# A change to a kernel

A Trainium2 kernel in raw Bass. Each change is traced through the code before it is run; then its result is given, and at the end why.

## The inputs

From the reference program:

~~~python
D_MODEL = 1024
BATCH = 1
SEQ = 256
DEPTH = 1
SSM_WIDTH = D_MODEL // 2
SSM_GROUP = 16
SSM_GROUPS = SSM_WIDTH // SSM_GROUP
SSM_STATE = 64
DT_MIN = 1e-3
DT_MAX = 1e-1
ATTN_HEADS = 8
HEAD_DIM = 64
ATTN_WIDTH = ATTN_HEADS * HEAD_DIM
MOBA_BLOCK = 256
MOBA_TOPK = 3
Q_CHUNK = 64
ROPE_THETA = 500000.0
ROT_DIM = HEAD_DIM // 4
IN_WIDTH = SSM_WIDTH + 3 * ATTN_WIDTH + 2 * D_MODEL
N_EXPERTS = 32
TOP_K = 4
D_FF = D_MODEL
SWIGLU_LIMIT = 7.0
SWIGLU_ALPHA = 1.702
EXPERT_ROWS = 256
RMS_EPS = 1e-5
kernel_name = 'hybrid_s5_moba_moe_block'
_drawn_inputs = setup_inputs
def setup_inputs(seed: int = 0) -> dict:
    key = jax.random.key(seed)
    ks = jax.random.split(key, 32)
    f32 = jnp.float32
    L, D, G, P, C = DEPTH, D_MODEL, SSM_GROUPS, SSM_STATE, SSM_GROUP
    def nrm(k, shape, scale):
        return jax.random.normal(k, shape, f32) * scale
    u01 = jax.random.uniform(ks[8], (L, G), f32)
    return {
        'x': nrm(ks[0], (BATCH, SEQ, D), 1.0),
        'c': nrm(ks[1], (BATCH, D), 1.0),
        'w_ada': nrm(ks[2], (L, D, 6 * D), D ** -0.5),
        'b_ada': nrm(ks[3], (L, 6 * D), 0.01),
        'g_mix': 1.0 + nrm(ks[4], (L, D), 0.01),
        'w_in': nrm(ks[5], (L, D, IN_WIDTH), D ** -0.5),
        'ssm_a_re': -0.5 + nrm(ks[6], (L, G, P), 0.01),
        'ssm_a_im': math.pi * jnp.arange(P, dtype=f32) + nrm(ks[7], (L, G, P), 0.01),
        'ssm_log_dt': math.log(DT_MIN) + u01 * (math.log(DT_MAX) - math.log(DT_MIN)),
        'ssm_b_re': nrm(ks[9], (L, G, P, C), (2 * C) ** -0.5),
        'ssm_b_im': nrm(ks[10], (L, G, P, C), (2 * C) ** -0.5),
        'ssm_c_re': nrm(ks[11], (L, G, C, P), (2 * P) ** -0.5),
        'ssm_c_im': nrm(ks[12], (L, G, C, P), (2 * P) ** -0.5),
        'ssm_d': nrm(ks[13], (L, SSM_WIDTH), 1.0),
        'w_glu': nrm(ks[14], (L, SSM_WIDTH, 2 * D), SSM_WIDTH ** -0.5),
        'w_attn_o': nrm(ks[15], (L, ATTN_WIDTH, D), ATTN_WIDTH ** -0.5),
        'w_out': nrm(ks[16], (L, D, D), D ** -0.5),
        'g_ffn': 1.0 + nrm(ks[17], (L, D), 0.01),
        'w_router': nrm(ks[18], (L, D, N_EXPERTS), D ** -0.5),
        'b_router': nrm(ks[19], (L, N_EXPERTS), 0.01),
        'w_gu': nrm(ks[20], (L, N_EXPERTS, D, 2 * D_FF), D ** -0.5),
        'b_gu': nrm(ks[21], (L, N_EXPERTS, 2 * D_FF), 0.01),
        'w_down': nrm(ks[22], (L, N_EXPERTS, D_FF, D), D_FF ** -0.5),
        'b_down': nrm(ks[23], (L, N_EXPERTS, D), 0.01),
        'g_final': 1.0 + nrm(ks[24], (D,), 0.01),
    }
def setup_inputs(seed=0):
    import zlib
    import numpy as np
    out = dict(_drawn_inputs(seed))
    spreads = {}
    factors = {'g_mix': 6.193,
     'ssm_a_re': 64.0,
     'ssm_log_dt': 20.947,
     'ssm_b_re': 22.472,
     'ssm_b_im': 32.195,
     'ssm_c_re': 25.152,
     'ssm_c_im': 22.018,
     'b_gu': 40.565,
     'b_down': 56.534,
     'g_final': 33.396,
     'ssm_a_im': 5.989,
     'g_ffn': 6.719,
     'b_router': 6.316}
    for name, (base, spread) in spreads.items():
        noise = np.random.default_rng([zlib.crc32(name.encode()), seed]).standard_normal(out[name].shape)
        drawn = base * np.exp(spread * noise) if base else spread * noise
        out[name] = jnp.asarray(drawn.astype(out[name].dtype))
    for name, factor in factors.items():
        out[name] = (out[name] * factor).astype(out[name].dtype)
    return out
~~~

## The kernel

This version passes the check below. Parts that the changes do not touch are left out, as marked.

~~~python
from contextlib import ExitStack
import numpy as np
import concourse.bass as bass
from concourse import mybir
F32 = mybir.dt.float32
I32 = mybir.dt.int32
ALU = mybir.AluOpType
ACT = mybir.ActivationFunctionType
AX = mybir.AxisListType
P = 128
D = 1024
T = 256
TT = T // P
KD = D // P
W = D // 2
KW = W // P
HEADS, HD = 8, 64
G, N, C = 32, 64, 16
ST = G * N // P
EXPERTS, TOPK = 32, 4
CAP = 64
OVER = 15
ITEMS = EXPERTS + OVER
# ... lines 24 to 29 left out
HALF = HD // 8
TWO_PI = 2.0 * np.pi
ROUND = 1.5 * 2.0 ** 23
C_ID, C_COS, C_SIN, C_ROT, C_TRI, C_CAUSAL = 0, 128, 384, 640, 768, 896
C_SLOT, C_TRI32, C_ID32, C_Q, C_E, C_MB, C_MC = 1280, 1344, 1376, 1408, 1424, 1425, 1427
C_ALL = 1429
BF16 = mybir.dt.bfloat16
R_C, R_GMIX, R_GFFN, R_ADA, R_D, R_ALL = 0, 8, 16, 24, 72, 76
SH1, SC1, GT1, SH2, SC2, GT2 = (8 * j for j in range(6))
# ... lines 39 to 44 left out
    turned = (p % HD < 2 * HALF)[:, None]
# ... lines 46 to 65 left out
def build(nc, x, c, w_ada, b_ada, g_mix, w_in, a_re, a_im, log_dt, b_re, b_im, c_re, c_im, ssm_d,
# ... lines 67 to 74 left out
    x_tok = sb("x_tok", [P, TT, D])
    xn_tok = sb("xn_tok", [P, TT, D])
    hT = sb("hT", [P, KD, T])
    cst = sb("cst", [P, C_ALL])
    ones = sb("ones", [P, P])
    cols = sb("cols", [P, R_ALL])
    mod = sb("mod", [P, 6 * KD])
    scale1 = sb("scale1", [P, KD])
    scale2 = sb("scale2", [P, KD])
    cond = sb("cond", [P, KD])
    condb = sb("condb", [P, KD, 32])
    stat = sb("stat", [P, 4, TT])
    ident = cst[:, C_ID:C_ID + P]
    zone = sb("zone", [P, 19456])
# ... lines 89 to 95 left out
    uT = cut(KW * T).rearrange("p (m t) -> p m t", m=KW)
# ... lines 97 to 103 left out
    BT = cut(2 * KW * P).rearrange("p (r m n) -> p r m n", r=2, m=KW)
    CT = cut(2 * KW * P).rearrange("p (r m n) -> p r m n", r=2, m=KW)
    gates = z.rearrange("p b r n -> p (b r n)")
    gate_mix, gate_ffn = gates[:, 0:D], gates[:, D:2 * D]
    xs = sb("xs", [P, 2, 2, 512])
    tmp = sb("tmp", [P, 2, 512])
    ptmp = sb("ptmp", [P, 512])
    modrow = (ptmp[:, :], tmp[:, 0, :], tmp[:, 1, :])
    gluT = ecos.rearrange("p s t -> p (s t)")[:, 0:KW * T].rearrange("p (m t) -> p m t", m=KW)
# ... lines 113 to 122 left out
    b_in = kT.rearrange("p m t -> p (m t)")[:, 0:512].rearrange("p (r s c) -> p r s c", r=2, s=ST)
    c_in = oT.rearrange("p m t -> p (m t)")[:, 0:512].rearrange("p (r m n) -> p r m n", r=2, m=KW)
# ... lines 125 to 127 left out
    Bblk = blk[:, 0:1024].rearrange("p (r s q c) -> p r s q c", r=2, s=ST, q=2)
    Cblk = blk[:, 1024:2048].rearrange("p (r m q n) -> p r m q n", r=2, m=KW, q=2)
    at[0] = 0
    acc = cut(TT * D).rearrange("p (i n) -> p i n", i=TT)
# ... lines 132 to 139 left out
    hotb = cut(CAP)
    bgu_rows = cut(2 * D)
    bdn_rows = cut(D)
    gfin = cut(D)
    xpart = cut(3 * TT * D // 2).bitcast(BF16).rearrange("p (c i d) -> p c i d", c=3, i=TT)
    wr = cut(KD * EXPERTS).rearrange("p (k e) -> p k e", k=KD)
    rowT = cut(2 * T).rearrange("p (j t) -> p j t", j=2)
# ... lines 147 to 149 left out
    top = cut(TT * 8).rearrange("p (i n) -> p i n", i=TT)
# ... lines 151 to 156 stand in the diff
    wI = sb("wI", [P, TT, COLS])
    itab = sb("itab", [1, 48], I32)
    icnt = sb("icnt", [1, 2], I32)
# ... lines 160 to 166 stand in the diff
        sc_up sc_read negmax expd probs probsT_up probsT_sb o_up o_sb mod2_up mod2_sb row_up row_sb y_skip gelu
        sig_ga sig_gb a_up sigb_set ya_set yb_up yb_used merged out_up x1 sq2 xn2 x2T_up h2_sb logit_up
        logit_sb top_set ex_set sel_set pos_up pos_sb rT_up rT_sb extra_set cum_up hot_set item_up item_sb zeroed
# ... lines 170 to 176 stand in the diff
        def link(ins):
            count[0] += 1
            ins.then_inc(s, 1)
            eng.wait_ge(s, count[0])
# ... lines 181 to 213 left out
    PIECE_ADA1, PIECE_IN, PIECE_ADA2, PIECE_GLU, PIECE_AO, PIECE_OUT = 0, 8, 24, 40, 44, 46
# ... lines 215 to 221 stand in the diff
        @block.sync
        def _(sp):
            sp.dma_start(rows[R_C:R_C + KD, :], c.rearrange("a (k p) -> (a k) p", p=P)).then_inc(S["rows_in"], 16)
            sp.dma_start(rows[R_GMIX:R_GMIX + KD, :], g_mix.rearrange("a (k p) -> (a k) p", p=P)).then_inc(S["rows_in"], 16)
# ... lines 226 to 236 stand in the diff
                gu = w_gu[0, bass.ds(e, 1)].rearrange("e (k p) n -> p (e k) n", p=P)
                dn = w_down[0, bass.ds(e, 1)].rearrange("e (k p) n -> p (e k) n", p=P)
                for j in range(SLOTS):
                    sp.wait_ge(w_used, item * SLOTS + (PRE + j - SLOTS + 1))
# ... lines 241 to 245 left out
            count = sp.value_load(icnt[0:1, 0:1], min_val=EXPERTS, max_val=ITEMS)
# ... lines 247 to 250 left out
            for i in range(TT):
                sp.wait_ge(S["fin_out"], i + 1)
                sp.dma_start(out[0, P * i:P * i + P, :], x_tok[:, i, :]).then_inc(S["out_stored"], 16)
            sp.wait_ge(S["out_stored"], 16 * TT)
        @block.tensor
        def _(pe):
            mm = nc.tensor.matmul
# ... lines 258 to 264 stand in the diff
                for k in ks:
# ... lines 266 to 283 left out
            for k in range(KD):
                for i in range(TT):
                    last = nc.tensor.transpose(ps[:, k // 2, (k % 2) * T + P * i:(k % 2) * T + P * i + P],
# ... lines 287 to 308 stand in the diff
                w = slot(n, 4)
                b = 2 * (g % 2)
                if h == 0:
                    if g < 2:
                        pe.wait_ge(S["h_sb"], KD)
# ... lines 314 to 338 left out
            def c_x(j):
                pe.wait_ge(S["xs_set"], j + 1)
                if j == 0:
                    pe.wait_ge(S["CT1_sb"], 1)
                if j % 2 == 0 and j >= 2:
                    pe.wait_ge(S["y_skip"], j // 2)
                for q in range(2):
                    s = 2 * j + q
                    m, a = s // 4, 32 * (s % 4)
                    for r in range(2):
# ... lines 349 to 356 stand in the diff
                else:
# ... lines 358 to 372 left out
            def weigh(h):
# ... lines 374 to 379 left out
                mm(ps[a:a + HD, 7, 0:T], v_tok[:, 0, HD * h:HD * h + HD], probT[:, 0:T], start=True, stop=False,
                   skip_group_check=True)
                mm(ps[a:a + HD, 7, P:T], v_tok[:, 1, HD * h:HD * h + HD], probT[:, T:3 * P], start=False, stop=True,
                   skip_group_check=True).then_inc(S["o_up"], 1)
            for n in range(16):
# ... lines 385 to 422 stand in the diff
                                  start=(kk == 0 and m % 2 == 0), stop=(kk == KW - 1), skip_group_check=True)
                last.then_inc(w_used, 1)
            for n in range(2):
# ... lines 426 to 428 left out
                for kk in range(KW):
                    for m in range(4):
# ... lines 431 to 436 stand in the diff
                    if i == 0:
                        take(PIECE_OUT + n)
# ... lines 439 to 444 stand in the diff
                            last = mm(ps[:, 4 + 2 * i + h, :], mergedT[:, k, P * i:P * i + P], w[:, kk, 512 * h:512 * h + 512],
                                      start=(k == 0), stop=(k == KD - 1))
                    if i == TT - 1:
# ... lines 448 to 468 stand in the diff
            pe.wait_ge(S["ones_set"], 1)
            pe.wait_ge(S["x1"], TT)
# ... lines 471 to 482 left out
            mm(ps[0:EXPERTS, 6, 1:2], cst[0:EXPERTS, C_TRI32:C_TRI32 + EXPERTS], chunk[:, 3:4], start=True, stop=True,
               skip_group_check=True)
# ... lines 485 to 495 stand in the diff
                    t = P * i + a
                    mm(ps[a:a + CAP, 4, 48 * i:48 * i + ITEMS], rowT[:, 0, t:t + CAP], hot[:, 0, 0:ITEMS], start=True, stop=False,
                       skip_group_check=True)
                    mm(ps[a:a + CAP, 4, 48 * i:48 * i + ITEMS], ones[:, 0:CAP], hot[:, 1, 0:ITEMS], start=False, stop=True,
                       skip_group_check=True)
                    mm(ps[a:a + CAP, 5, 48 * i:48 * i + ITEMS], rowT[:, 1, t:t + CAP], hot[:, 0, 0:ITEMS], start=True, stop=True,
                       skip_group_check=True)
            mm(ps[0:1, 6, 8:8 + ITEMS], cst[:, C_E:C_E + 1], hot[:, 0, 0:ITEMS], start=True, stop=True,
               skip_group_check=True).then_inc(S["item_up"], 1)
            def gather():
                for f in range(KD):
                    for i in range(TT):
                        for c in range(3):
                            last = mm(ps[:, 2, CAP * f:CAP * f + CAP], xpart[:, c, i, P * f:P * f + P], pick[:, i, :],
                                      start=(i == 0 and c == 0), stop=(i == TT - 1 and c == 2), skip_group_check=True)
# ... lines 511 to 517 stand in the diff
            count = pe.value_load(icnt[0:1, 0:1], min_val=EXPERTS, max_val=ITEMS)
# ... lines 519 to 533 left out
            def item(i):
# ... lines 535 to 540 left out
                for j in range(GU_PIECES):
                    pe.wait_ge(arrived[slot_of[j]], i * 16 + 16 * (round_of[j] + 1))
                    w = slot(PRE + j, 1)
                    for b in range(2):
                        for h in range(2):
                            last = mm(ps[CAP * h:CAP * h + CAP, b, :], hg[:, j, :],
                                      w[:, 0, D * b + 512 * h:D * b + 512 * h + 512],
                                      start=False, stop=(j == GU_PIECES - 1), skip_group_check=True)
                    last.then_inc(w_used, 1)
# ... lines 550 to 555 stand in the diff
                last.then_inc(S["actT_up"], 1)
                pe.wait_ge(S["actT_sb"], i + 1)
                for j in range(DN_PIECES):
                    pe.wait_ge(arrived[slot_of[GU_PIECES + j]], i * 16 + 16 * (round_of[GU_PIECES + j] + 1))
                    w = slot(PRE + GU_PIECES + j, 2)
                    for kk in range(2):
# ... lines 562 to 568 stand in the diff
            with pe.If(count > EXPERTS):
# ... lines 570 to 574 left out
        def _(act):
            link = linker(act, S["lnA"])
            act.dma_start(are[:, :], a_re[0].rearrange("(s q) p -> s (q p)", q=2)).then_inc(S["ssm_in"], 16)
            act.dma_start(aim[:, :], a_im[0].rearrange("(s q) p -> s (q p)", q=2)).then_inc(S["ssm_in"], 16)
# ... lines 579 to 587 stand in the diff
            nc.scalar.activation(sprow[:, 0, :], sprow[:, 5, :], ACT.Exp).then_inc(S["mag_set"], 1)
            act.wait_ge(S["angle_set"], 1)
            nc.scalar.activation(sprow[:, 2, :], sprow[:, 6, :], ACT.Sin).then_inc(S["trig_set"], 1)
            nc.scalar.activation(sprow[:, 7, :], sprow[:, 6, :], ACT.Sin, scale=0.5).then_inc(S["trig_set"], 1)
            act.wait_ge(S["x_in"], 16)
            act.wait_ge(S["lnD"], 1)
            for i in range(TT):
                link(nc.scalar.activation(hT[:, 4 * i:4 * i + 4, :].rearrange("p k t -> p (k t)"), x_tok[:, i, :], ACT.Square,
                                          accum_out=stat[:, 0, i:i + 1]))
            nc.scalar.activation(stat[:, 1, :], stat[:, 0, :], ACT.Sqrt, bias=stat[:, 3, 0:1], scale=1.0 / D).then_inc(S["sq1"], 1)
# ... lines 598 to 616 stand in the diff
                    last = nc.scalar.activation(prob[:, a:b], prob[:, a:b], ACT.Exp, bias=mx[:, h % 2, j:j + 1],
                                                scale=HD ** -0.5, accum_out=mx[:, h % 2, 2 + j:3 + j])
# ... lines 619 to 623 left out
                nc.scalar.copy(oT[a:a + HD, h // 2, :], ps[a:a + HD, 7, 0:T]).then_inc(S["o_sb"], 1)
            for g, dst in enumerate((qT, kT, uT, v_tok, gaT[:, 0:4, :], gaT[:, 4:8, :], gbT[:, 0:4, :], gbT[:, 4:8, :])):
# ... lines 626 to 643 stand in the diff
                nc.scalar.activation(sigb, ps[:, 4 * h + 2:4 * h + 4, :].rearrange("p b (m t) -> p (b m) t", t=T), ACT.Sigmoid).then_inc(S["sigb_set"], 1)
            act.wait_ge(S["merged"], 2)
            act.dma_start(wr[:, :, :], w_router[0].rearrange("(k p) e -> p k e", p=P)).then_inc(S["late_in"], 16)
            act.dma_start(brt[:, :], b_router.to_broadcast([P, EXPERTS])).then_inc(S["late_in"], 16)
            act.wait_ge(S["zeroed"], 1)
            act.dma_start(bgu_rows[0:EXPERTS, :], b_gu[0]).then_inc(S["late_in"], 16)
            act.dma_start(bdn_rows[0:EXPERTS, :], b_down[0]).then_inc(S["late_in"], 16)
# ... lines 651 to 666 stand in the diff
                nc.scalar.copy(xpart[:, 1, i], gate_rest[:, i, :]).then_inc(S["xm_set"], 1)
# ... lines 668 to 679 stand in the diff
                act.wait_ge(S["pwT_up"], i + 1)
                nc.scalar.copy(pickwT.rearrange("p h t -> p (h t)"), ps[:, 5, :]).then_inc(S["pwT_sb"], 1)
# ... lines 682 to 691 left out
            with act.If(count > EXPERTS):
                with act.Fori(EXPERTS, ITEMS) as i:
                    with act.If(i < count):
# ... lines 695 to 701 stand in the diff
                nc.scalar.activation(stat[:, 1, i:i + 1], stat[:, 0, i:i + 1], ACT.Sqrt, bias=stat[:, 3, 0:1], scale=1.0 / D).then_inc(S["sq3"], 1)
        @block.gpsimd
        def _(pool):
# ... lines 705 to 715 left out
            for j in range(8):
# ... lines 717 to 731 left out
                nc.gpsimd.tensor_tensor(xi, xi, t, ALU.add).then_inc(S["xs_set"], 1)
                pool.wait_ge(S["xs_set"], j + 1)
            pool.wait_ge(S["merged"], 2)
# ... lines 735 to 740 stand in the diff
        @block.vector
        def _(dve):
# ... lines 743 to 756 left out
            def mod_group(ap, n):
                return ap[:, 2 * KD * n:2 * KD * (n + 1)].rearrange("p (j c) -> p c j", j=4)
            def modT(bank):
                return ps[:, bank, :].rearrange("p (c j r) -> p c j r", c=4, j=4)[:, :, :, 0]
# ... lines 761 to 796 left out
            for i in range(TT):
                V.tensor_scalar(xn_tok[:, i, :], x_tok[:, i, :], stat[:, 2, i:i + 1], None, ALU.mult).then_inc(S["xn1"], 1)
# ... lines 799 to 804 stand in the diff
            ci = sprm[:, 4, :].unsqueeze(2).to_broadcast([P, ST, C])
            t0 = tmp[:, 0, 0:256].rearrange("p (s c) -> p s c", s=ST)
# ... lines 807 to 815 left out
            last.then_inc(S["Bblk_set"], 1)
            for r in range(2):
                for q in range(2):
                    last = V.tensor_scalar(Cblk[:, r, :, q, :], c_in[:, r], cst[:, C_MC + q:C_MC + q + 1], None, ALU.mult)
# ... lines 820 to 834 stand in the diff
                for m in range(KW):
                    t = tmp[:, m % 2, 0:T]
# ... lines 837 to 857 left out
                V.tensor_tensor(zz[0], br, cs, ALU.mult).then_inc(S["turn"], 1)
                V.tensor_tensor(tz[0], bi, sn, ALU.mult).then_inc(S["turn"], 1)
                V.tensor_tensor(zz[1], bi, cs, ALU.mult).then_inc(S["turn"], 1)
# ... lines 861 to 863 left out
                V.tensor_tensor(zz[0], zz[0], tz[0], ALU.add).then_inc(S["turned"], 1)
                V.tensor_tensor(zz[1], zz[1], tz[1], ALU.subtract).then_inc(S["turned"], 1)
# ... lines 866 to 876 left out
                V.tensor_reduce(mx[:, b, 0:1], prob[:, 0:P], AX.X, ALU.max).then_inc(S["row_max"], 1)
                V.tensor_reduce(mx[:, b, 1:2], prob[:, P:3 * P], AX.X, ALU.max).then_inc(S["row_max"], 1)
# ... lines 879 to 882 left out
                V.tensor_scalar(prob[:, 0:P], prob[:, 0:P], mx[:, b, 2:3], None, ALU.mult).then_inc(S["probs_half"], 1)
# ... lines 884 to 886 left out
            def skip(m):
                dve.wait_ge(S["xs_read"], 2 * m + 2)
                V.scalar_tensor_tensor(uT[:, m, :], uT[:, m, :], cols[:, R_D + m:R_D + m + 1],
                                       ps[:, 6, (m % 2) * T:(m % 2) * T + T], ALU.mult, ALU.add).then_inc(S["y_skip"], 1)
# ... lines 891 to 902 left out
            for h in range(HEADS):
# ... lines 904 to 913 stand in the diff
                if n == 1:
                    link(last)
            last.then_inc(S["mod2_sb"], 1)
            dve.wait_ge(S["mod2_sb"], 1)
# ... lines 918 to 924 left out
            for h in range(2):
# ... lines 926 to 929 left out
                V.tensor_tensor(ybT[:, m4, :], ps[:, 2 * h:2 * h + 2, :].rearrange("p b (m t) -> p (b m) t", t=T),
# ... lines 931 to 943 stand in the diff
# ... lines 944 to 948 left out
                V.tensor_tensor(x_tok[:, i, :], x_tok[:, i, :], scr, ALU.add).then_inc(S["x1"], 1)
                dve.wait_ge(S["x1"], i + 1)
                dve.wait_ge(S["sq2"], i + 1)
# ... lines 952 to 957 stand in the diff
                dve.wait_ge(S["logit_up"], i + 1)
                link(V.tensor_tensor(lg[:, i, :], ps[:, 4 + i, 0:EXPERTS], brt[:, :], ALU.add))
# ... lines 960 to 968 left out
                V.tensor_tensor(sel[:, i, :], sel[:, i, :], eq[:, i, :], ALU.add).then_inc(S["sel_set"], 1)
# ... lines 970 to 972 left out
# ... lines 973 to 980 stand in the diff
            link(V.tensor_copy(chunk[:, 0:1], ps[0:EXPERTS, 6, 0:1]))
# ... lines 982 to 988 stand in the diff
            link(V.tensor_tensor(chunk[:, 5:6], chunk[:, 4:5], chunk[:, 3:4], ALU.subtract))
            iq = cst[0:EXPERTS, C_Q:C_Q + OVER]
# ... lines 991 to 994 left out
# ... lines 995 to 1001 stand in the diff
            slots = cst[:, C_SLOT:C_SLOT + CAP]
# ... lines 1003 to 1011 left out
            def expert_of(i):
                V.tensor_copy(hotb, hot[:, 0, bass.ds(i, 1)].to_broadcast([P, CAP])).then_inc(S["hotb_set"], 1)
            def modulated(done):
                dve.wait_ge(S["hg_up"], done)
                V.tensor_tensor(hg, ps[:, 2, :].rearrange("p (f s) -> p f s", f=KD),
                                scale2[:, :].unsqueeze(2).to_broadcast([P, KD, CAP]), ALU.mult).then_inc(S["hg_half"], 1)
                dve.wait_ge(S["hg_half"], done)
# ... lines 1019 to 1025 stand in the diff
                dve.wait_ge(S["pwT_up"], i)
# ... lines 1027 to 1031 left out
            def add_item(i):
                for t in range(TT):
                    for h in range(2):
                        dve.wait_ge(S["comb_up"], i * 4 + (2 * t + h + 1))
                        V.tensor_tensor(acc[:, t, 512 * h:512 * h + 512], acc[:, t, 512 * h:512 * h + 512], ps[:, 6 + h, :],
                                        ALU.add).then_inc(S["comb_add"], 1)
            def item(i):
# ... lines 1039 to 1045 left out
                V.tensor_tensor(gate, gate, sig, ALU.mult).then_inc(S["gate_s"], 1)
# ... lines 1047 to 1055 stand in the diff
                with dve.Fori(EXPERTS, ITEMS) as i:
# ... lines 1057 to 1067 stand in the diff
                V.scalar_tensor_tensor(x_tok[:, i, :], x_tok[:, i, :], stat[:, 2, i:i + 1], gfin, ALU.mult, ALU.mult).then_inc(S["fin_out"], 1)
# ... lines 1069 to 1083 left out
~~~

## The check

Each version is built for the chip and then run in the instruction-level simulator with its race detector on. The run must end, and the outputs must be finite and agree with the reference within bounds. A version can fail by a data race, a semaphore race, a deadlock, NaN or inf, wrong values, a read of memory that it has not written, or a refusal by the build. The simulator fills memory that was never written with NaN and refuses most reads of bytes that still belong to an earlier tile.

## Change 1, to the kernel above

~~~diff
--- before.py
+++ after.py
@@ -151,6 +151,7 @@
     rs = cut(TT * 4).rearrange("p (i n) -> p i n", i=TT)
     chunk = cut(8)[0:EXPERTS, :]
     assert at[0] <= 4096 * 2 + 1024 * 5 + 2048
+    squares = tmp.rearrange("p r n -> p (r n)")
     gate_rest = zone[:, 0:TT * D].rearrange("p (i d) -> p i d", i=TT)
     hot = sb("hot", [P, 3, 48])
     posI = sb("posI", [P, TT, COLS])
@@ -160,7 +161,7 @@
     ps = ctx.enter_context(nc.psum_tensor("ps", [P, 8, 512], F32))
     arrived = [sem(f"arrived{s}") for s in range(SLOTS)]
     w_used = sem("w_used")
-    names = """x_in const_in rows_in ssm_in bc_in late_in out_stored
+    names = """x_in ident_in const_in rows_in ssm_in bc_in late_in out_stored
         ones_set cols_up cols_sb cond_set ssm_rows sprm_up sprm_sb Bblk_set Cblk0_set Cblk1_set
         BT_up CT0_up CT1_up BT_sb CT0_sb CT1_sb phases mod_up modrow_sb modT_up mod1_sb sq1 xn1 xT_up h_sb
         proj_up proj_sb bu_up bu_read scanned z_read xs_set xs_read rot_up rot_read rope_set
@@ -170,7 +171,7 @@
         hotb_set bias_up acc_set pick_set hg_up hg_sb gu_up gated sig_set act_set y_sb pickw_set pwT_up
         pwT_sb actT_up actT_sb comb_up comb_add ysb_zero exp_end fin sq3 fin_out
         dt_set mag_set trig_set lrdt_set angle_set phase_lo pick_half pickw_half hg_half gates_up up_c gate_s xh_set xr_set xm_set x_split
-        scale1_set turn turned row_max probs_half sqsum2 sqsum3 acc_half lnD lnA lnP cond_half""".split()
+        ffn_gated x_but_last scale1_set turn turned row_max probs_half sqsum2 sqsum3 acc_half lnD lnA lnP cond_half""".split()
     S = {n: sem(n) for n in names}
     def linker(eng, s):
         count = [0]
@@ -215,7 +216,6 @@
     GU_PIECES, DN_PIECES = 8, 4
     slot_of = [(PRE + j) % SLOTS for j in range(SLOTS)]
     round_of = [(PRE + j) // SLOTS for j in range(SLOTS)]
-    BIAS_BANKS = ((0, 1), (7, 2))
     def slot(n, k):
         return ring[:, n % SLOTS, :].rearrange("p (k n) -> p k n", k=k)
     with nc.Block() as block:
@@ -226,11 +226,13 @@
             sp.dma_start(rows[R_GFFN:R_GFFN + KD, :], g_ffn.rearrange("a (k p) -> (a k) p", p=P)).then_inc(S["rows_in"], 16)
             sp.dma_start(rows[R_ADA:R_ADA + 6 * KD, :], b_ada.rearrange("a (k p) -> (a k) p", p=P)).then_inc(S["rows_in"], 16)
             sp.dma_start(rows[R_D:R_D + KW, :], ssm_d.rearrange("a (k p) -> (a k) p", p=P)).then_inc(S["rows_in"], 16)
-            sp.dma_start(cst[:, :], const).then_inc(S["const_in"], 16)
+            sp.dma_start(ident, const[:, C_ID:C_ID + P]).then_inc(S["ident_in"], 16)
             for n, src in enumerate(pieces):
                 if n >= SLOTS:
                     sp.wait_ge(w_used, n - SLOTS + 1)
                 sp.dma_start(slot(n, src.shape[1]), src).then_inc(arrived[n % SLOTS], 16)
+                if n == KD:
+                    sp.dma_start(cst[:, P:], const[:, P:]).then_inc(S["const_in"], 16)
                 if n == 3:
                     sp.dma_start(x_tok[:, :, :], x[0].rearrange("(i p) d -> p i d", p=P)).then_inc(S["x_in"], 16)
             def expert_load(item, e):
@@ -258,7 +260,7 @@
             def take(n):
                 pe.wait_ge(arrived[n % SLOTS], 16 * (n // SLOTS + 1))
             pe.wait_ge(S["rows_in"], 80)
-            pe.wait_ge(S["const_in"], 16)
+            pe.wait_ge(S["ident_in"], 16)
             nc.tensor.transpose(ps[:, 7, 0:R_ALL], rows[:, :], cst[0:R_ALL, C_ID:C_ID + R_ALL]).then_inc(S["cols_up"], 1)
             pe.wait_ge(S["cond_set"], 1)
             def modulation_products(first, bank, ks):
@@ -287,22 +289,7 @@
                                                xn_tok[:, i, P * k:P * k + P], ident)
             last.then_inc(S["xT_up"], 1)
             modulation_products(PIECE_ADA1, 5, range(6, 8))
-            pe.wait_ge(S["Bblk_set"], 1)
-            pe.wait_ge(S["sprm_sb"], 1)
-            for r in range(2):
-                for m in range(KW):
-                    last = nc.tensor.transpose(ps[:, 6 + r, P * m:P * m + P],
-                                               Bblk[:, r, 4 * m:4 * m + 4].rearrange("p s q c -> p (s q c)"), ident)
-            last.then_inc(S["BT_up"], 1)
             modulation_columns(5, 0)
-            for r in range(2):
-                pe.wait_ge(S[f"Cblk{r}_set"], 1)
-                if r == 1:
-                    pe.wait_ge(S["BT_sb"], 1)
-                for m in range(KW):
-                    last = nc.tensor.transpose(ps[:, 4 + 2 * r, P * m:P * m + P],
-                                               Cblk[:, r, m].rearrange("p q n -> p (q n)"), ident)
-                last.then_inc(S[f"CT{r}_up"], 1)
             def proj(g, h):
                 n = PIECE_IN + 2 * g + h
                 take(n)
@@ -349,8 +336,25 @@
                         last = mm(ps[a:a + 32, 6, (m % 2) * T:(m % 2) * T + T], CT[:, r, m, a:a + 32],
                                   xs[:, j % 2, r, T * q:T * q + T], start=(r == 0), stop=(r == 1), skip_group_check=True)
                 last.then_inc(S["xs_read"], 1)
+            def b_and_c():
+                pe.wait_ge(S["Bblk_set"], 1)
+                pe.wait_ge(S["sprm_sb"], 1)
+                for r in range(2):
+                    for m in range(KW):
+                        last = nc.tensor.transpose(ps[:, 6 + r, P * m:P * m + P],
+                                                   Bblk[:, r, 4 * m:4 * m + 4].rearrange("p s q c -> p (s q c)"), ident)
+                last.then_inc(S["BT_up"], 1)
+                for r in range(2):
+                    pe.wait_ge(S[f"Cblk{r}_set"], 1)
+                    if r == 1:
+                        pe.wait_ge(S["BT_sb"], 1)
+                    for m in range(KW):
+                        last = nc.tensor.transpose(ps[:, 4 + 2 * r, P * m:P * m + P],
+                                                   Cblk[:, r, m].rearrange("p q n -> p (q n)"), ident)
+                    last.then_inc(S[f"CT{r}_up"], 1)
             def rotate(src, n):
                 pe.wait_ge(S["proj_sb"], 1 + n)
+                pe.wait_ge(S["const_in"], 16)
                 if n == 0:
                     pe.wait_ge(S["CT0_sb"], 1)
                     pe.wait_ge(S["mod1_sb"], 1)
@@ -385,38 +389,39 @@
                 if n >= 8:
                     scores(n - 8)
                 proj(n // 2, n % 2)
+                if n == 1:
+                    b_and_c()
                 if n == 2:
                     rotate(qT, 0)
                 if n == 4:
                     rotate(kT, 1)
                 if 6 <= n < 14:
                     b_u(n - 6)
-                if n >= 10:
-                    c_x(n - 10)
+                if n >= 8:
+                    c_x(n - 8)
                 if n >= 8:
                     weigh(n - 8)
             pe.wait_ge(S["proj_sb"], 7)
             modulation_products(PIECE_ADA2, 0, range(KD))
-            c_x(6)
             modulation_columns(0, 1)
-            c_x(7)
             modulation_products(PIECE_ADA2 + KD, 1, range(KD))
             modulation_columns(1, 2)
-            pe.wait_ge(S["mod2_sb"], 1)
-            pe.wait_ge(S["proj_sb"], 8)
-            for j, t in enumerate((GT1, GT2)):
-                for k in range(KD):
-                    b = (2, 0)[j] + k // 4
-                    last = mm(ps[:, b, P * (k % 4):P * (k % 4) + P], mod[:, t + k:t + k + 1].to_broadcast([P, P]), ident,
-                              start=True, stop=True, skip_group_check=True)
-                last.then_inc(S["row_up"], 1)
             for n, b in enumerate((0, 2, 4, 6)):
                 take(PIECE_GLU + n)
                 w = slot(PIECE_GLU + n, 4)
                 if n == 0:
-                    pe.wait_ge(S["row_sb"], 2)
+                    pe.wait_ge(S["mod2_sb"], 1)
+                    pe.wait_ge(S["proj_sb"], 8)
                     pe.wait_ge(S["gelu"], 1)
                     pe.wait_ge(S["o_sb"], HEADS)
+                if n == 2:
+                    for j, t in enumerate((GT1, GT2)):
+                        for k in range(KD):
+                            bank = 4 + 2 * j + k // 4
+                            last = mm(ps[:, bank, P * (k % 4):P * (k % 4) + P], mod[:, t + k:t + k + 1].to_broadcast([P, P]), ident,
+                                      start=True, stop=True, skip_group_check=True)
+                        last.then_inc(S["row_up"], 1)
+                    pe.wait_ge(S["row_sb"], 2)
                 for kk in range(KW):
                     for m in range(4):
                         last = mm(ps[:, b + m // 2, (m % 2) * T:(m % 2) * T + T], w[:, kk, P * m:P * m + P], gluT[:, kk, :],
@@ -431,6 +436,22 @@
                         last = mm(ps[:, 2 * n + m // 2, (m % 2) * T:(m % 2) * T + T], w[:, kk, P * m:P * m + P], oT[:, kk, :],
                                   start=(kk == 0 and m % 2 == 0), stop=(kk == KW - 1), skip_group_check=True)
                 last.then_inc(w_used, 1)
+            def router_columns(i):
+                pe.wait_ge(S["xn2"], i + 1)
+                pe.wait_ge(S["yb_used"], 2)
+                for k in range(KD):
+                    last = nc.tensor.transpose(ps[:, 2 * i + k // 4, P * (k % 4):P * (k % 4) + P], xn_tok[:, i, P * k:P * k + P], ident)
+                last.then_inc(S["x2T_up"], 1)
+            def router(i):
+                pe.wait_ge(S["x1"], 1)
+                pe.wait_ge(S["late_in"], 80)
+                pe.wait_ge(S["h2_sb"], KD * (i + 1))
+                for k in range(KD):
+                    for h in range(2):
+                        a = P * i + CAP * h
+                        last = mm(ps[CAP * h:CAP * h + CAP, 4 + i, 0:EXPERTS], hT[:, k, a:a + CAP], wr[:, k, :],
+                                  start=(k == 0), stop=(k == KD - 1), skip_group_check=True)
+                last.then_inc(S["logit_up"], 1)
             for i in range(TT):
                 for n in range(4):
                     w = slot(PIECE_OUT + n, 2)
@@ -439,6 +460,8 @@
                         if n == 0:
                             pe.wait_ge(S["ya_set"], 2)
                         pe.wait_ge(S["merged"], 1 if n < 2 else 2)
+                    if i == 1 and n == 2:
+                        router_columns(0)
                     for kk in range(2):
                         k = 2 * n + kk
                         for h in range(2):
@@ -448,21 +471,9 @@
                         last.then_inc(w_used, 1)
                 if i == 0:
                     last.then_inc(S["out_up"], 1)
-            pe.wait_ge(S["yb_used"], 2)
-            pe.wait_ge(S["x1"], 1)
-            pe.wait_ge(S["late_in"], 80)
-            for i in range(TT):
-                pe.wait_ge(S["xn2"], i + 1)
-                for k in range(KD):
-                    last = nc.tensor.transpose(ps[:, 2 * i + k // 4, P * (k % 4):P * (k % 4) + P], xn_tok[:, i, P * k:P * k + P], ident)
-                last.then_inc(S["x2T_up"], 1)
-                pe.wait_ge(S["h2_sb"], KD * (i + 1))
-                for k in range(KD):
-                    for h in range(2):
-                        a = P * i + CAP * h
-                        last = mm(ps[CAP * h:CAP * h + CAP, 4 + i, 0:EXPERTS], hT[:, k, a:a + CAP], wr[:, k, :],
-                                  start=(k == 0), stop=(k == KD - 1), skip_group_check=True)
-                last.then_inc(S["logit_up"], 1)
+            router(0)
+            router_columns(1)
+            router(1)
             sel = rt[:, 0]
             tri = cst[:, C_TRI:C_TRI + P]
             pe.wait_ge(S["sel_set"], TT)
@@ -485,11 +496,6 @@
             mm(ps[0:1, 6, 2:3], ones[0:EXPERTS, 0:1], chunk[:, 3:4], start=True, stop=True,
                skip_group_check=True).then_inc(S["cum_up"], 1)
             pe.wait_ge(S["rT_sb"], 1)
-            for i in range(TT):
-                for h in range(2):
-                    last = mm(ps[:, BIAS_BANKS[i][h], :], rowT[:, 1, P * i:P * i + P], bdn_rows[:, 512 * h:512 * h + 512],
-                              start=True, stop=True)
-                last.then_inc(S["bias_up"], 1)
             pe.wait_ge(S["hot_set"], 1)
             for i in range(TT):
                 for a in (0, CAP):
@@ -511,7 +517,6 @@
                 last.then_inc(S["hg_up"], 1)
             pe.wait_ge(S["pick_set"], 1)
             pe.wait_ge(S["x_split"], TT)
-            pe.wait_ge(S["acc_set"], 2)
             gather()
             pe.wait_ge(S["ysb_zero"], 1)
             pe.wait_ge(S["item_sb"], 4)
@@ -550,6 +555,9 @@
                 pe.wait_ge(S["pick_set"], i + 2)
                 gather()
                 combine(i)
+                for h in range(2):
+                    mm(ps[CAP * h:CAP * h + CAP, 3, :], hotb, bdn_rows[:, 512 * h:512 * h + 512],
+                       start=True, stop=False, skip_group_check=True)
                 pe.wait_ge(S["act_set"], i + 1)
                 for j in range(4):
                     last = nc.tensor.transpose(ps[:, 4, P * j:P * j + P], act_[:, P * j:P * j + P], ident)
@@ -562,7 +570,7 @@
                         k = 2 * j + kk
                         for h in range(2):
                             last = mm(ps[CAP * h:CAP * h + CAP, 3, :], actT[:, k % 4, k // 4, :], w[:, kk, 512 * h:512 * h + 512],
-                                      start=(k == 0), stop=(k == KD - 1), skip_group_check=True)
+                                      start=False, stop=(k == KD - 1), skip_group_check=True)
                     last.then_inc(w_used, 1)
             with pe.Fori(0, EXPERTS) as i:
                 item(i)
@@ -579,9 +587,6 @@
             act.dma_start(ldt[:, :], log_dt.rearrange("a (s q) -> (a s) q", q=2)).then_inc(S["ssm_in"], 16)
             act.wait_ge(S["cols_sb"], 1)
             nc.scalar.activation(cond[:, :], cols[:, R_C:R_C + KD], ACT.Sigmoid).then_inc(S["cond_half"], 1)
-            for r, (b, cc) in enumerate(((b_re, c_re), (b_im, c_im))):
-                act.dma_start(b_in[:, r], b[0].rearrange("(s q) p c -> (q p) s c", q=2)).then_inc(S["bc_in"], 16)
-                act.dma_start(c_in[:, r], cc[0].rearrange("(m g) c p -> (g c) m p", m=KW)).then_inc(S["bc_in"], 16)
             act.wait_ge(S["ssm_in"], 48)
             nc.scalar.activation(ldt[:, :], ldt[:, :], ACT.Exp).then_inc(S["dt_set"], 1)
             act.wait_ge(S["lrdt_set"], 1)
@@ -598,19 +603,16 @@
             def row_copy(n):
                 act.wait_ge(w_used, (KD, PIECE_ADA2 + KD, PIECE_ADA2 + 2 * KD)[n])
                 nc.scalar.copy(modrow[n], ps[:, (5, 0, 1)[n], :]).then_inc(S["modrow_sb"], 1)
-            act.wait_ge(S["BT_up"], 1)
-            nc.scalar.copy(BT[:, :, :, :].rearrange("p r m n -> p (r m n)"), ps[:, 6:8, :].rearrange("p b n -> p (b n)")).then_inc(S["BT_sb"], 1)
             row_copy(0)
+            for r, (b, cc) in enumerate(((b_re, c_re), (b_im, c_im))):
+                act.dma_start(b_in[:, r], b[0].rearrange("(s q) p c -> (q p) s c", q=2)).then_inc(S["bc_in"], 16)
+                act.dma_start(c_in[:, r], cc[0].rearrange("(m g) c p -> (g c) m p", m=KW)).then_inc(S["bc_in"], 16)
             act.wait_ge(S["mod1_sb"], 1)
             act.wait_ge(S["scale1_set"], 1)
             act.wait_ge(S["xT_up"], 1)
             for k in range(KD // 2, KD):
                 nc.scalar.activation(hT[:, k, :], ps[:, k // 2, (k % 2) * T:(k % 2) * T + T], ACT.Identity,
                                      bias=mod[:, SH1 + k:SH1 + k + 1], scale=scale1[:, k:k + 1]).then_inc(S["h_sb"], 1)
-            for r in range(2):
-                act.wait_ge(S[f"CT{r}_up"], 1)
-                nc.scalar.activation(CT[:, r].rearrange("p m n -> p (m n)"), ps[:, 4 + 2 * r, :], ACT.Copy,
-                                     scale=(1.0 if r == 0 else -1.0)).then_inc(S[f"CT{r}_sb"], 1)
             def head(h):
                 act.wait_ge(S["negmax"], h + 1)
                 for j, (a, b) in enumerate(((0, P), (P, 3 * P))):
@@ -626,18 +628,26 @@
                 act.wait_ge(w_used, PIECE_IN + 2 * g + 2)
                 nc.scalar.copy(dst, ps[:, 2 * (g % 2):2 * (g % 2) + 2, :].rearrange(
                     "p b (m t) -> p (b m) t", t=dst.shape[2])).then_inc(S["proj_sb"], 1)
+                if g == 0:
+                    act.wait_ge(S["BT_up"], 1)
+                    nc.scalar.copy(BT[:, :, :, :].rearrange("p r m n -> p (r m n)"), ps[:, 6:8, :].rearrange("p b n -> p (b n)")).then_inc(S["BT_sb"], 1)
+                    for r in range(2):
+                        act.wait_ge(S[f"CT{r}_up"], 1)
+                        nc.scalar.activation(CT[:, r].rearrange("p m n -> p (m n)"), ps[:, 4 + 2 * r, :], ACT.Copy,
+                                             scale=(1.0 if r == 0 else -1.0)).then_inc(S[f"CT{r}_sb"], 1)
                 if g >= 3 and g < 7:
                     head(2 * g - 6), head(2 * g - 5)
+            act.wait_ge(S["y_skip"], KW)
+            nc.scalar.activation(gluT, uT, ACT.Gelu_apprx_tanh).then_inc(S["gelu"], 1)
             row_copy(1)
             row_copy(2)
-            for j, dst in enumerate((gate_mix, gate_ffn)):
-                act.wait_ge(S["row_up"], j + 1)
-                nc.scalar.copy(dst[:, :], ps[:, (2, 0)[j]:(2, 0)[j] + 2, :].rearrange("p b n -> p (b n)")).then_inc(S["row_sb"], 1)
-            act.wait_ge(S["y_skip"], KW)
-            nc.scalar.activation(gluT, uT, ACT.Gelu_apprx_tanh).then_inc(S["gelu"], 1)
             nc.scalar.activation(gaT, gaT, ACT.Sigmoid).then_inc(S["sig_ga"], 1)
             nc.scalar.activation(gbT, gbT, ACT.Sigmoid).then_inc(S["sig_gb"], 1)
             for h in range(2):
+                if h == 1:
+                    for j, dst in enumerate((gate_mix, gate_ffn)):
+                        act.wait_ge(S["row_up"], j + 1)
+                        nc.scalar.copy(dst[:, :], ps[:, 4 + 2 * j:6 + 2 * j, :].rearrange("p b n -> p (b n)")).then_inc(S["row_sb"], 1)
                 act.wait_ge(w_used, PIECE_GLU + 2 * h + 2)
                 if h == 1:
                     act.wait_ge(S["ya_set"], 1)
@@ -651,16 +661,15 @@
             act.dma_start(gfin, g_final.rearrange("(a d) -> a d", a=1).to_broadcast([P, D])).then_inc(S["late_in"], 16)
             for i in range(TT):
                 act.wait_ge(S["x1"], i + 1)
-                nc.scalar.activation(hT[:, 4 * i:4 * i + 4, :].rearrange("p k t -> p (k t)"), x_tok[:, i, :], ACT.Square,
-                                     accum_out=stat[:, 0, i:i + 1]).then_inc(S["sqsum2"], 1)
+                nc.scalar.activation(squares, x_tok[:, i, :], ACT.Square, accum_out=stat[:, 0, i:i + 1]).then_inc(S["sqsum2"], 1)
                 act.wait_ge(S["sqsum2"], i + 1)
                 nc.scalar.activation(stat[:, 1, i:i + 1], stat[:, 0, i:i + 1], ACT.Sqrt, bias=stat[:, 3, 0:1], scale=1.0 / D).then_inc(S["sq2"], 1)
-            for i in range(TT):
                 act.wait_ge(S["x2T_up"], i + 1)
-                for k in range(KD):
+                for k in range(i * KD // 2, KD):
                     nc.scalar.activation(hT[:, k, P * i:P * i + P], ps[:, 2 * i + k // 4, P * (k % 4):P * (k % 4) + P], ACT.Identity,
                                          bias=mod[:, SH2 + k:SH2 + k + 1], scale=scale2[:, k:k + 1]).then_inc(S["h2_sb"], 1)
                 nc.scalar.copy(xpart[:, 0, i], xn_tok[:, i, :]).then_inc(S["xh_set"], 1)
+            for i in range(TT):
                 act.wait_ge(S["top_set"], i + 1)
                 nc.scalar.activation(rt[:, 3, i, :], lg[:, i, :], ACT.Exp, bias=rs[:, i, 0:1]).then_inc(S["ex_set"], 1)
                 act.wait_ge(S["xr_set"], i + 1)
@@ -668,12 +677,6 @@
             act.wait_ge(S["rT_up"], 1)
             act.wait_ge(S["zeroed"], 1)
             nc.scalar.copy(rowT[0:EXPERTS, :, :].rearrange("p j t -> p (j t)"), ps[0:EXPERTS, 3, :]).then_inc(S["rT_sb"], 1)
-            act.wait_ge(S["x_split"], TT)
-            for i in range(TT):
-                act.wait_ge(S["bias_up"], i + 1)
-                for h in range(2):
-                    last = nc.scalar.copy(acc[:, i, 512 * h:512 * h + 512], ps[:, BIAS_BANKS[i][h], :])
-                    last.then_inc(S["acc_half" if h == 0 else "acc_set"], 1)
             act.wait_ge(S["item_sb"], 4)
             count = act.value_load(icnt[0:1, 0:1], min_val=EXPERTS, max_val=ITEMS)
             def combine_copies(i):
@@ -695,7 +698,7 @@
                         item(i)
             combine_copies(count)
             for i in range(TT):
-                act.wait_ge(S["fin"], i + 1)
+                act.wait_ge(S["fin"], 2 * i + 2)
                 nc.scalar.activation(xn_tok[:, i, :], x_tok[:, i, :], ACT.Square,
                                      accum_out=stat[:, 0, i:i + 1]).then_inc(S["sqsum3"], 1)
                 act.wait_ge(S["sqsum3"], i + 1)
@@ -735,6 +738,13 @@
             for dst in (bgu_rows, bdn_rows):
                 link(nc.gpsimd.memset(dst, 0.0))
             nc.gpsimd.memset(rowT, 0.0).then_inc(S["zeroed"], 1)
+            for i in range(TT):
+                pool.wait_ge(S["xh_set"], i + 1)
+                nc.gpsimd.tensor_tensor(gate_rest[:, i, :], xn_tok[:, i, :], xpart[:, 0, i], ALU.subtract).then_inc(S["xr_set"], 1)
+                pool.wait_ge(S["xm_set"], i + 1)
+                nc.gpsimd.tensor_tensor(xpart[:, 2, i], gate_rest[:, i, :], xpart[:, 1, i], ALU.subtract).then_inc(S["x_split"], 1)
+                pool.wait_ge(S["x_split"], i + 1)
+            link(nc.gpsimd.memset(acc, 0.0))
             pool.wait_ge(w_used, PRE)
             link(nc.gpsimd.memset(pickw, 0.0))
             nc.gpsimd.memset(ysb, 0.0).then_inc(S["ysb_zero"], 1)
@@ -799,6 +809,15 @@
             dve.wait_ge(S["sprm_up"], 1)
             V.tensor_copy(sprm[:, :, :].rearrange("p j s -> p (j s)"), ps[:, 6, 0:5 * ST]).then_inc(S["sprm_sb"], 1)
             dve.wait_ge(S["sprm_sb"], 1)
+            dve.wait_ge(S["modT_up"], 1)
+            V.tensor_tensor(mod_group(mod, 0), modT(5), mod_group(cols[:, R_ADA:R_ADA + 6 * KD], 0), ALU.add).then_inc(S["mod1_sb"], 1)
+            dve.wait_ge(S["mod1_sb"], 1)
+            V.scalar_tensor_tensor(scale1[:, :], mod[:, SC1:SC1 + KD], 1.0, cols[:, R_GMIX:R_GMIX + KD], ALU.add, ALU.mult).then_inc(S["scale1_set"], 1)
+            dve.wait_ge(S["scale1_set"], 1)
+            dve.wait_ge(S["xT_up"], 1)
+            for k in range(KD // 2):
+                V.tensor_scalar(hT[:, k, :], ps[:, k // 2, (k % 2) * T:(k % 2) * T + T], scale1[:, k:k + 1],
+                                mod[:, SH1 + k:SH1 + k + 1], ALU.mult, ALU.add).then_inc(S["h_sb"], 1)
             dve.wait_ge(S["bc_in"], 64)
             dve.wait_ge(S["const_in"], 16)
             cr = sprm[:, 3, :].unsqueeze(2).to_broadcast([P, ST, C])
@@ -820,15 +839,6 @@
                     if q == 0:
                         link(last)
                 last.then_inc(S[f"Cblk{r}_set"], 1)
-            dve.wait_ge(S["modT_up"], 1)
-            V.tensor_tensor(mod_group(mod, 0), modT(5), mod_group(cols[:, R_ADA:R_ADA + 6 * KD], 0), ALU.add).then_inc(S["mod1_sb"], 1)
-            dve.wait_ge(S["mod1_sb"], 1)
-            V.scalar_tensor_tensor(scale1[:, :], mod[:, SC1:SC1 + KD], 1.0, cols[:, R_GMIX:R_GMIX + KD], ALU.add, ALU.mult).then_inc(S["scale1_set"], 1)
-            dve.wait_ge(S["scale1_set"], 1)
-            dve.wait_ge(S["xT_up"], 1)
-            for k in range(KD // 2):
-                V.tensor_scalar(hT[:, k, :], ps[:, k // 2, (k % 2) * T:(k % 2) * T + T], scale1[:, k:k + 1],
-                                mod[:, SH1 + k:SH1 + k + 1], ALU.mult, ALU.add).then_inc(S["h_sb"], 1)
             def rotary(n):
                 dst = (qT, kT)[n]
                 dve.wait_ge(S["rot_up"], n + 1)
@@ -904,10 +914,8 @@
                 head(h)
                 if h + 2 < 8:
                     recurrence(h + 2)
-                if h in (3, 5):
-                    skip((h - 3) // 2)
-            skip(2)
-            skip(3)
+                if h % 2 == 1:
+                    skip(h // 2)
             for n in (1, 2):
                 dve.wait_ge(S["modT_up"], n + 1)
                 last = V.tensor_tensor(mod_group(mod, n), modT(n - 1), mod_group(cols[:, R_ADA:R_ADA + 6 * KD], n), ALU.add)
@@ -931,13 +939,6 @@
                                 gbT[:, m4, :], ALU.mult).then_inc(S["yb_used"], 1)
                 dve.wait_ge(S["yb_used"], h + 1)
                 V.tensor_tensor(mergedT[:, m4, :], mergedT[:, m4, :], ybT[:, m4, :], ALU.add).then_inc(S["merged"], 1)
-            def part_rest(i):
-                dve.wait_ge(S["xh_set"], i + 1)
-                V.tensor_tensor(gate_rest[:, i, :], xn_tok[:, i, :], xpart[:, 0, i], ALU.subtract).then_inc(S["xr_set"], 1)
-            def part_last(i):
-                dve.wait_ge(S["xm_set"], i + 1)
-                V.tensor_tensor(xpart[:, 2, i], gate_rest[:, i, :], xpart[:, 1, i], ALU.subtract).then_inc(S["x_split"], 1)
-                dve.wait_ge(S["x_split"], i + 1)
             dve.wait_ge(S["row_sb"], 2)
             for i in range(TT):
                 if i == 0:
@@ -952,6 +953,10 @@
                 link(V.reciprocal(stat[:, 2, i:i + 1], stat[:, 1, i:i + 1]))
                 V.tensor_scalar(xn_tok[:, i, :], x_tok[:, i, :], stat[:, 2, i:i + 1], None, ALU.mult).then_inc(S["xn2"], 1)
                 dve.wait_ge(S["xn2"], i + 1)
+            dve.wait_ge(S["x2T_up"], TT)
+            for k in range(KD // 2):
+                V.tensor_scalar(hT[:, k, P:T], ps[:, 2, P * k:P * k + P], scale2[:, k:k + 1],
+                                mod[:, SH2 + k:SH2 + k + 1], ALU.mult, ALU.add).then_inc(S["h2_sb"], 1)
             sel, pos, wgt, ex, eq, run = (rt[:, j] for j in range(6))
             dve.wait_ge(S["ones_set"], 1)
             for i in range(TT):
@@ -973,8 +978,6 @@
                 link(V.tensor_reduce(rs[:, i, 2:3], ex[:, i, :], AX.X, ALU.add))
                 link(V.reciprocal(rs[:, i, 2:3], rs[:, i, 2:3]))
                 link(V.tensor_scalar(wgt[:, i, :], ex[:, i, :], rs[:, i, 2:3], None, ALU.mult))
-                if i == 0:
-                    part_rest(0), part_last(0)
             dve.wait_ge(S["pos_up"], 1)
             V.scalar_tensor_tensor(pos, ps[:, 7, 0:TT * EXPERTS].rearrange("p (i e) -> p i e", i=TT), 1.0, sel,
                                    ALU.add, ALU.mult).then_inc(S["pos_sb"], 1)
@@ -982,7 +985,6 @@
             link(V.tensor_scalar(chunk[:, 1:2], chunk[:, 0:1], float(CAP), None, ALU.is_gt))
             link(V.tensor_scalar(chunk[:, 2:3], chunk[:, 0:1], float(2 * CAP), chunk[:, 1:2], ALU.is_gt, ALU.add))
             V.tensor_scalar(chunk[:, 3:4], chunk[:, 0:1], float(3 * CAP), chunk[:, 2:3], ALU.is_gt, ALU.add).then_inc(S["extra_set"], 1)
-            part_rest(1)
             dve.wait_ge(S["extra_set"], 1)
             dve.wait_ge(S["cum_up"], 1)
             link(V.tensor_copy(chunk[:, 4:5], ps[0:EXPERTS, 6, 1:2]))
@@ -995,7 +997,6 @@
             link(V.tensor_scalar(base, iq, chunk[:, 5:6], 1.0, ALU.subtract, ALU.add))
             link(V.scalar_tensor_tensor(base, base, -float(CAP), oh, ALU.mult, ALU.mult))
             V.tensor_copy(hot[0:EXPERTS, 0, 0:EXPERTS], cst[0:EXPERTS, C_ID32:C_ID32 + EXPERTS]).then_inc(S["hot_set"], 1)
-            part_last(1)
             dve.wait_ge(S["item_up"], 1)
             V.tensor_copy(posI[:, :, 1:1 + ITEMS], ps[:, 4, 0:TT * 48].rearrange("p (i n) -> p i n", i=TT)[:, :, 0:ITEMS]).then_inc(S["item_sb"], 1)
             dve.wait_ge(S["item_sb"], 1)
@@ -1019,7 +1020,6 @@
                 V.tensor_tensor(hg, hg, mod[:, SH2:SH2 + KD].unsqueeze(2).to_broadcast([P, KD, CAP]), ALU.add).then_inc(S["hg_sb"], 1)
             expert_of(0)
             modulated(1)
-            dve.wait_ge(S["acc_set"], TT)
             dve.wait_ge(S["ysb_zero"], 1)
             count = dve.value_load(icnt[0:1, 0:1], min_val=EXPERTS, max_val=ITEMS)
             def weights_of(col, i):
@@ -1047,9 +1047,10 @@
                 dve.wait_ge(S["gate_s"], i + 1)
                 dve.wait_ge(S["up_c"], i + 1)
                 V.scalar_tensor_tensor(act_, up, 1.0, gate, ALU.add, ALU.mult).then_inc(S["act_set"], 1)
-                expert_of(i + 1)
                 modulated(i + 2)
                 add_item(i)
+                dve.wait_ge(S["actT_up"], i + 1)
+                expert_of(i + 1)
             with dve.Fori(0, EXPERTS) as i:
                 item(i)
             with dve.If(count > EXPERTS):
@@ -1057,11 +1058,20 @@
                     with dve.If(i < count):
                         item(i)
             weights_of(count, count)
-            add_item(count)
-            for i in range(TT):
-                dve.wait_ge(S["comb_add"], count * 4 + 4)
-                link(V.tensor_tensor(acc[:, i, :], acc[:, i, :], gate_ffn[:, :], ALU.mult))
-                V.tensor_tensor(x_tok[:, i, :], x_tok[:, i, :], acc[:, i, :], ALU.add).then_inc(S["fin"], 1)
+            for t in range(TT):
+                V.tensor_tensor(acc[:, t, :], acc[:, t, :], gate_ffn[:, :], ALU.mult).then_inc(S["ffn_gated"], 1)
+            for t in range(TT):
+                dve.wait_ge(S["ffn_gated"], t + 1)
+                V.tensor_tensor(x_tok[:, t, :], x_tok[:, t, :], acc[:, t, :], ALU.add).then_inc(S["x_but_last"], 1)
+            dve.wait_ge(S["x_but_last"], TT)
+            for t in range(TT):
+                for h in range(2):
+                    n = 2 * t + h
+                    c = slice(512 * h, 512 * h + 512)
+                    dve.wait_ge(S["comb_up"], count * 4 + (n + 1))
+                    V.tensor_tensor(acc[:, t, c], ps[:, 6 + h, :], gate_ffn[:, c], ALU.mult).then_inc(S["comb_add"], 1)
+                    dve.wait_ge(S["comb_add"], count * 4 + (n + 1))
+                    V.tensor_tensor(x_tok[:, t, c], x_tok[:, t, c], acc[:, t, c], ALU.add).then_inc(S["fin"], 1)
             for i in range(TT):
                 dve.wait_ge(S["sq3"], i + 1)
                 link(V.reciprocal(stat[:, 2, i:i + 1], stat[:, 1, i:i + 1]))
~~~

### Trace

1. Inventory, in diff order.
- `squares` views `tmp`.
- Semaphores added: `ident_in`, `ffn_gated`, `x_but_last`.
- The constants DMA is split into `ident` and `cst[:, P:]`, the latter issued at piece 8.
- PE: B/C transposes move into `b_and_c()` at n==1. `c_x` runs two trips earlier. Gate-row products move to GLU n==2, banks 4-7. Router columns of token tile 0 move into the output loop. The `BIAS_BANKS` products go, and a down-bias product goes into bank 3 per item.
- ACT: b/c loads, BT/CT copies, gelu and gate copies move. Squares go to `tmp`. The second h2 tile is shared with DVE. The `acc` copies go.
- Pool takes the `x_split` work and zeroes `acc`.
- DVE: `mod1` moves earlier, `skip` moves earlier, `expert_of` moves later, and the final add is rewritten.

2. Constants. PE waits `ident_in` 16, and its transposes use columns 0..127. `rotate` adds `const_in` 16 for C_ROT, and DVE waits `const_in` before C_MB/C_MC. The second DMA writes disjoint columns. Piece 8 waits for nothing, not even `w_used`: `n >= SLOTS` first holds at piece 12. Closed.

3. Early order. DVE now waits `modT_up` 1 before `bc_in` 64. PE reaches `modulation_columns(5, 0)` without B or C. ACT does `row_copy(0)`, then the four b/c DMAs, then its half of `h_sb`. PE proj 0 needs `h_sb` 8: 4 from DVE, 4 from ACT, none depending on B. `b_and_c` runs after proj n=1. ACT copies g=0, then waits `BT_up`. b_in lies in kT, written only at g=1 after `BT_up`; c_in lies in oT, written later still. The lines placing `blk` are left out. No cycle.

4. Does the earlier `c_x` close a cycle? At n=8, `c_x(0)` needs recurrence 0, fed by `b_u(0)` at n=6. At n=10, `c_x(2)` needs `y_skip` 1, meaning `skip(0)` after DVE h=1. That needs scores(1) at n=9, b_u(3) at n=9 and `xs_read` 2 from c_x(1) at n=9. At n=12, `y_skip` 2 needs scores(3), b_u(5) and c_x(3), all at n=11. At n=14, `y_skip` 3 needs scores(5), b_u(7) and c_x(5), all at n=13. ACT head 5 follows the g=5 copy (proj through n=11) and the weigh of head 4 at n=12. c_x(7) at n=15 needs recurrence 7 from DVE h=5. Everything required is already issued. Bank 6 is guarded by the even-j `y_skip` wait.

5. Gate rows. GLU n=0 waits `mod2_sb`, `proj_sb` 8, `gelu`, `o_sb` 8, so banks 0-3 are free, bank 6 is free through gelu (after `y_skip` 4), and bank 7 through `o_sb`. At n==2 the rows use 4+2j+k//4 = 4,5,6,7. ACT copies them after finishing the h=0 sigmoid, which needs only GLU pieces 0 and 1. PE waits `row_sb` 2 before overwriting bank 4. Closed.

6. Router overlap. `router_columns(0)` fills banks 0 and 1 after `yb_used` 2 while output tile 1 uses 6 and 7. `xn2` 1 follows `out_up` 1, so it is reachable. ACT gives 8 `h2_sb` for tile 0. DVE's four wait for `x2T_up` 2, issued by PE only after router(0) met `h2_sb` 8, so they cannot satisfy that wait. For tile 1, ACT does k=4..7 in bank 3 and DVE k=0..3 in bank 2: different banks, total 16. Writing `squares` for i=1 needs `x1` 2, and DVE waits `sq2` 1 before leaving tile 0.

7. Does the earlier `gate_rest` write hit `mergedT`, still read by PE? `gate_rest` is zone columns 0..2047. The retained assertion limits the second layout to 15360 of 19456 columns, consistent with live data above it, but `mergedT`'s placement is left out. GLU readers of `gluT` precede `x2T_up`, and `xh_set` follows that. No conflict is printed.

8. Pool. It waits `xh_set`, writes `gate_rest`, and raises `xr_set`. ACT reads it and raises `xm_set`, and Pool then writes `xpart[:,2]` and waits `x_split`. Only SBUF is touched, legal for Pool. The `acc` memset aliases `gate_rest` but follows both `x_split` waits and ACT's reads. `ysb_zero` follows the linked memset, and DVE waits `ysb_zero` 1 before adding. The removed `acc_set` waits are covered.

9. Down bias. The bank-3 product uses `hotb` and `bdn_rows`, both [128,*] with the tail zeroed, landed under `late_in` 80. start=True covers partitions 0-63 and 64-127; later products use start=False. The Trainium skill's PSUM page says such writes add where the bits are set, and the transposes between go to bank 4. Bank 3's old value is what ACT copied to `ysb`; combine(i) reads `ysb` first, its waits being left out. DVE overwrites `hotb` only after `actT_up` i+1, raised by a transpose behind the bias product, and the Trainium skill's TensorE page gives MATMULs program-order completion. The weight now arrives through `pickw`, so each assigned token gets w·(y+b), as before. At i=46, `expert_of` reads column 47 of 48.

10. Item cycle. DVE: `modulated(i+2)`, `add_item(i)`, then `actT_up`. PE: gather, combine, bias, transposes, and only in the next item its waits on `hotb`. Order agrees.

11. Final add. Is `acc[:, 1, :]` complete when gated? The last item's adds raise `comb_add` to 4·count. Combine for n=3 waits for bank 7's previous reader, so `comb_up` orders tile 0. For tile 1, no printed line waits on `comb_add` 4·count. `expert_of` and `weights_of(count, count)` lie between. The body of `weights_of` is left out after its `pwT_up` wait; a `pickw_half` semaphore exists, and a DVE wait on it would order the earlier adds. The Trainium skill's VectorE page warns that DRAIN does not make a dependent read safe, while one intervening operation removed the stale read it measured. This access stays open.

12. The rest of the tail: gating is waited by `ffn_gated`, x by `x_but_last` 2, and each half by `comb_up` 4·count+n+1. The product is waited by `comb_add`. ACT waits `fin` 2 and 4, matching two increments per tile. PE's bank reuse still sees `comb_add`.

13. Weighing. No certain fault appears: deadlock, bank and value checks close. The riskiest access is the gating of `acc[:, 1, :]`, closed only if `weights_of` waits on its own half step; otherwise a data race is reported. The forecast leans to a pass, with that race as the main alternative.

Verdict before the run: it passes the check (chance of passing: 66 in 100).

### Result

The version failed with a data race.

~~~text
RaceCondition: Single-core race (core 0)
READ(zone) without proper synchronization with prior op WRITE(zone) which is DVE instruction #882, but this READ is only synchronized with DVE instructions through #881.
Prior Instruction I-2932 : DVE TensorTensor wait:S[comb_up]>=R[DVE_tmp_2929] out=[dt.float32@zone_set+1024:[[19456, 128], [1, 512]]] in=[dt.float32@zone_set+1024:[[19456, 128], [1, 512]], dt.float32@ps_set+3072:[[4096, 128], [1, 512]]] op=AluOpType.add  update:S[comb_add]++1
Current Instruction I-3054 : DVE TensorTensor out=[dt.float32@zone_set+1024:[[19456, 128], [1, 1024]]] in=[dt.float32@zone_set+1024:[[19456, 128], [1, 1024]], dt.float32@zone_set+16384:[[19456, 128], [1, 1024]]] op=AluOpType.mult  update:S[ffn_gated]++1
~~~

## Trying a fix

Step 11 left this fault open. DVE #882, the `comb_add` add from bank 6 (`ps_set+3072`), writes `acc[:, 1, 0:512]` at `zone_set+1024`; I-3054 gates it, synchronized only through #881. A wait for `comb_add` 4·count before the gating loop covers this and the following add.

~~~diff
--- before.py
+++ after.py
@@ -1059,4 +1059,5 @@
                         item(i)
             weights_of(count, count)
+            dve.wait_ge(S["comb_add"], count * 4)
             for t in range(TT):
                 V.tensor_tensor(acc[:, t, :], acc[:, t, :], gate_ffn[:, :], ALU.mult).then_inc(S["ffn_gated"], 1)
~~~

Each of the count items raises `comb_add` four times on DVE, so the wait is reachable before the last combine's products and orders all earlier adds. Later `comb_add` increments follow the wait. No cycle arises: those adds depend only on combines already issued. The tail's remaining DVE reads, up to the `fin` adds, are guarded by `ffn_gated`, `x_but_last`, `comb_up` and `comb_add`. The remaining risk is a hidden tail race or wrong values from the moved down bias; a pass is expected. Chance of passing: 88 in 100.

The patched version passed the check.

The pass confirms that the wait for `comb_add` 4·count closes the reported race and that nothing it hid fails the check; the patched version was not run on a chip. The patch cures the fault by a real completion wait. It keeps the early gating of `acc` ahead of the last combine, and gives up only that tile 0's multiply could start before the tile 1 adds complete. The wait could also stand between the two gating multiplies: no wait lies between them, so the message's boundary at #881 covers both tile 0 adds for the first multiply as well. That placing was not run.

## Why change 1 failed

The deciding rule comes from the message: issue order on VectorE is not synchronization. Before the change, `dve.wait_ge(S["comb_add"], count * 4 + 4)` stood ahead of the gating, after the final `add_item(count)`, and so covered every earlier add. By the page that step 11 names, DRAIN does not make such a read safe, but one intervening VectorE operation removed the stale reads measured there; here the tile 1, h=1 add and the tile 0 multiply, among others, lie between.

On a chip. Only the checker objects to this; by the code and the pages no harm to the result on a chip follows (not run).

The trace in hindsight. Step 11 reached the right access and wrote "no printed line waits on `comb_add` 4·count". It then let `pickw_half`, a name in the semaphore list, count as a possible wait inside `weights_of`, and step 13 leaned to a pass with that access still open. The body of `weights_of` is not printed, but the message settles the point: the read is synchronized with DVE only through #881, so no wait there covers #882.

The diff was enough to weigh it the other way. It deletes `dve.wait_ge(S["comb_add"], count * 4 + 4)` and places the first new `comb_add` wait, `count * 4 + (n + 1)`, after the gating multiplies. Step 1 recorded only "the final add is rewritten" and did not list that wait as removed. Step 11's argument that `comb_up` orders tile 0 agrees with the message's boundary, and step 12's later waits are right but come too late for this read.

To carry over. When a change moves work ahead of the last step of an accumulation, check that each read of the accumulator still comes after a wait that orders all the earlier accumulating writes to the bytes it reads, even when writer and reader share VectorE. That can be a wait for their full count, as here, or a chain through another semaphore, as `comb_up` gives for tile 0. Do not let a semaphore's name stand in for that wait.
